# A change to a kernel

A Trainium2 kernel in Tile for eight cores. Each change is traced through the code before it is run; then its result is given, and at the end why.

## The inputs

From the reference program:

~~~python
D_MODEL = 2048
BATCH = 1
SEQ = 256
DEPTH = 1
N_META = 16
HEAD_DIM = 128
Q_BLOCK = 128
ROPE_THETA = 10000.0
EPS = 1e-6
NEG = -1e30
A_HEADS = 8
A_WIDTH = A_HEADS * HEAD_DIM
A_KV_RANK = 512
IDX_HEADS = 16
IDX_DIM = 64
TOPK_MAX = 256
B_HEADS = 8
B_WIDTH = B_HEADS * HEAD_DIM
N_GROUPS = 4
EXPERTS_PER_GROUP = 4
N_EXPERTS = N_GROUPS * EXPERTS_PER_GROUP
TOP_K_IN_GROUP = 2
D_FF_EXPERT = 512
IN_SPLITS = (A_WIDTH, A_KV_RANK, IDX_HEADS * IDX_DIM, IDX_DIM, IDX_HEADS,
             B_WIDTH, B_WIDTH, B_WIDTH, B_HEADS, D_MODEL, D_MODEL)
IN_WIDTH = (A_WIDTH + A_KV_RANK + IDX_HEADS * IDX_DIM + IDX_DIM + IDX_HEADS
            + 3 * B_WIDTH + B_HEADS + 2 * D_MODEL)
kernel_name = 'hybrid_dsa_fox_hier_moe'
_drawn_inputs = setup_float32
def setup_float32(seed: int = 0) -> dict:
    key = jax.random.key(0)
    ks = jax.random.split(key, 24)
    f32 = jnp.float32
    def nrm(k, shape, scale):
        return jax.random.normal(k, shape, f32) * scale
    def gain(k, shape):
        return 1.0 + 0.05 * jax.random.normal(k, shape, f32)
    return {
        'x': nrm(ks[0], (BATCH, SEQ, D_MODEL), 1.0),
        'meta_tokens': nrm(ks[1], (N_META, D_MODEL), 1.0),
        'g_mix': gain(ks[2], (DEPTH, D_MODEL)),
        'w_in': nrm(ks[3], (DEPTH, D_MODEL, IN_WIDTH), D_MODEL ** -0.5),
        'g_kv': gain(ks[4], (DEPTH, A_KV_RANK)),
        'w_kv_up': nrm(ks[5], (DEPTH, A_KV_RANK, 2 * A_WIDTH), A_KV_RANK ** -0.5),
        'g_idx_k': gain(ks[6], (DEPTH, IDX_DIM)),
        'b_f': 3.0 + nrm(ks[7], (DEPTH, B_HEADS), 0.5),
        'w_branch_a': nrm(ks[8], (DEPTH, A_WIDTH, D_MODEL), A_WIDTH ** -0.5),
        'w_branch_b': nrm(ks[9], (DEPTH, B_WIDTH, D_MODEL), B_WIDTH ** -0.5),
        'w_out': nrm(ks[10], (DEPTH, D_MODEL, D_MODEL), D_MODEL ** -0.5),
        'g_ffn': gain(ks[11], (DEPTH, D_MODEL)),
        'w_group': nrm(ks[12], (DEPTH, D_MODEL, N_GROUPS), D_MODEL ** -0.5),
        'b_group': nrm(ks[13], (DEPTH, N_GROUPS), 0.01),
        'w_expert': nrm(ks[14], (DEPTH, D_MODEL, N_EXPERTS), D_MODEL ** -0.5),
        'b_expert': nrm(ks[15], (DEPTH, N_EXPERTS), 0.01),
        'w_gate_e': nrm(ks[16], (DEPTH, N_EXPERTS, D_MODEL, D_FF_EXPERT), D_MODEL ** -0.5),
        'w_up_e': nrm(ks[17], (DEPTH, N_EXPERTS, D_MODEL, D_FF_EXPERT), D_MODEL ** -0.5),
        'w_down_e': nrm(ks[18], (DEPTH, N_EXPERTS, D_FF_EXPERT, D_MODEL), D_FF_EXPERT ** -0.5),
        'g_final': gain(ks[19], (D_MODEL,)),
    }
def setup_float32(seed=0):
    import zlib
    import numpy as np
    out = dict(_drawn_inputs(seed))
    spreads = {}
    factors = {'b_group': 3.516, 'b_expert': 17.9}
    for name, (base, spread) in spreads.items():
        noise = np.random.default_rng([zlib.crc32(name.encode()), seed]).standard_normal(out[name].shape)
        drawn = base * np.exp(spread * noise) if base else spread * noise
        out[name] = __import__('jax').numpy.asarray(drawn.astype(out[name].dtype))
    for name, factor in factors.items():
        out[name] = (out[name] * factor).astype(out[name].dtype)
    return out
def setup_inputs():
    return {k: jnp.asarray(v).astype(jnp.bfloat16) for k, v in setup_float32(0).items()}
~~~

## The kernel

This version passes the check below.

~~~python
import numpy as np
import ml_dtypes
import concourse.bass as bass
from concourse import mybir
BF = mybir.dt.bfloat16
F32 = mybir.dt.float32
ALU = mybir.AluOpType
ACT = mybir.ActivationFunctionType
AX = mybir.AxisListType
GROUPS = [list(range(8))]
EPS = 1e-6
NEG = -1e30
SH = ("core_a", "core_b", "hbm")
T = 272
NB = 512
CAP = 32
def input_shard_spec():
    return {
        "b_f": (None, SH),
        "w_branch_a": (None, None, SH),
        "w_branch_b": (None, None, SH),
        "w_out": (None, None, SH),
        "g_ffn": (None, SH),
        "w_group": (None, SH, None),
        "w_expert": (None, SH, None),
        "w_gate_e": (None, SH, None, None),
        "w_up_e": (None, SH, None, None),
        "w_down_e": (None, SH, None, None),
        "g_final": (SH,),
    }
def _positions():
    return np.concatenate([np.arange(16, 272), np.arange(16)])
def _rope(dim):
    half = dim // 2
    inv = 10000.0 ** (-np.arange(half, dtype=np.float64) / half)
    ang = inv[np.arange(128) % half][:, None] * _positions()[None, :]
    return np.cos(ang), np.sin(ang)
def _rot(dim):
    half = dim // 2
    r = np.zeros((128, 128))
    for m in range(128):
        if m % dim < half:
            r[m + half, m] = -1.0
        else:
            r[m - half, m] = 1.0
    return r
def _pack(packs):
    off, o = {}, 0
    for n, a in packs:
        off[n] = (o, a.shape[1])
        o += a.shape[1]
    return np.concatenate([a for _, a in packs], 1), off
def _tables():
    p = np.arange(128)
    ck, sk = _rope(128)
    ci, si = _rope(64)
    up = (p[:, None] <= p[None, :]).astype(np.float64)
    sel = (p[:, None] % 32 == p[None, :] % 32).astype(np.float64)
    r64 = _rot(64)
    dup = (p[:, None] == (p[None, :] % 64)).astype(np.float64)
    rdup = np.zeros((128, 128))
    rdup[0:64, :] = np.concatenate([r64[0:64, 0:64], r64[0:64, 0:64]], 1)
    kidx = np.tile(np.concatenate([np.arange(256.0), -np.ones(16)])[None], (128, 1))
    c1, o1 = _pack([("r64", r64), ("dup", dup), ("rdup", rdup), ("up", up), ("one", np.ones((128, 128))),
                    ("ci", ci), ("si", si)])
    c2, o2 = _pack([("sel", sel), ("kidx", kidx), ("r128", _rot(128)), ("ck", ck), ("sk", sk)])
    jm = (p[:, None] // 32 == np.arange(4)[None, :]).astype(np.float64)
    cf, of = _pack([
        ("idf", np.eye(128)), ("jm", jm), ("slot", np.where(p % 64 < CAP, p % 64 + 1.0, -1000.0)[:, None]), ("iota", np.tile(np.where(np.arange(64) < CAP, np.arange(1, 65.0), -1000.0)[None], (128, 1))),
        ("pidx", np.stack([p, p + 128.0], 1)),
    ])
    qx = np.stack([32.0 * r + (p % 32) for r in range(8)])[:, :, None]
    b = ml_dtypes.bfloat16
    return np.eye(128).astype(b), c1.astype(b), o1, c2.astype(b), o2, cf.astype(np.float32), of, qx.astype(np.float32)
def kernel(tc, ins, outs):
    nc = tc.nc
    V, S, G, PE = nc.vector, nc.scalar, nc.gpsimd, nc.tensor
    out = outs[0]
    pid = nc.sync.partition_id()
    pidv = V.partition_id()
    idn, c1n, off1, c2n, off2, cfn, foff, qxn = _tables()
    id_d, c1_d, c2_d = nc.inline_tensor(idn, name="idc"), nc.inline_tensor(c1n, name="c1"), nc.inline_tensor(c2n, name="c2")
    cf_d, qx_d = nc.inline_tensor(cfn, name="cf"), nc.inline_tensor(qxn, name="qx")
    TOK = [(128, 0), (128, 128), (16, 256)]
    from contextlib import ExitStack
    with ExitStack() as top:
        top.enter_context(tc.manual_schedule())
        main = top.enter_context(tc.sbuf_pool(name="main", bufs=1))
        psum = top.enter_context(tc.psum_pool(name="psum", bufs=8))
        def ps(shape, dt=F32):
            return psum.tile(shape, dt, name="ps", tag="ps")
        def sb(name, shape, dt=F32, **kw):
            return main.tile(shape, dt, name=name, **kw)
        ID = sb("ID", [128, 128], BF)
        C1 = sb("C1", [128, c1n.shape[1]], BF)
        C2 = sb("C2", [128, c2n.shape[1]], BF)
        CF = sb("CF", [128, cfn.shape[1]])
        def c(n, a=0, b=None):
            t, offs = (C1, off1) if n in off1 else (C2, off2)
            o, w = offs[n]
            return t[:, o + a:o + (w if b is None else b)]
        def f(n):
            o, w = foff[n]
            return CF[:, o:o + w]
        EPSC = sb("EPSC", [128, 1])
        G.memset(EPSC[:], EPS)
        S.preload_act_table_set("natural_log_exp_and_others")
        MH = sb("MH", [128, 2])
        G.memset(MH[:], -0.5)
        def rsqrt(dst, src, tmp, scale=1.0, bias=0.0):
            S.activation(tmp, src, ACT.Ln, scale=scale, bias=bias)
            S.activation(dst, tmp, ACT.Exp, scale=-0.5)
        WU0 = sb("WU0", [128, 16, NB], BF)
        XX = sb("XX", [128, 4096 + 16 * T], BF, tag="wu1")
        KV = sb("KV", [64, 4096 + 16 * T], BF, tag="wg1")
        WB = sb("WB", [128, 2, 8, 256], BF, tag="WB")
        WBA, WBB = WB[:, 0], WB[:, 1]
        WO = sb("WO", [128, 16, 256], BF)
        WR = sb("WR", [128, 2, 20], BF)
        WRf = sb("WRf", [128, 2, 20])
        XO = sb("XO", [128, 2, 256], BF)
        GF = sb("GF", [128, 256], BF)
        GL = sb("GL", [128, 256], BF)
        RB = sb("RB", [128, 20], BF)
        gates = [sb(f"gate{b}", [128, 2, 256], BF) for b in range(2)]
        mB = sb("mB", [128, 2, 256])
        X = XX[:, 0:4096].rearrange("p (t d) -> p t d", t=2)
        xT = XX[:, 4096:].rearrange("p (k t) -> p k t", k=16)
        XM = sb("XM", [128, 2048], BF, tag="wvf")
        fb = sb("fb", [128, 2, 8], BF)
        fbG = sb("fbG", [128, 8, 2, 8], BF)
        wkvu = KV[:, 0:2048].rearrange("p (s c) -> p s c", s=8)
        wkvs = KV[:, 2048:4096].rearrange("p (s c) -> p s c", s=8)
        ckv_all = KV[:, 4096:4096 + 8 * T].rearrange("p (s c) -> p s c", s=8)
        csq = KV[:, 4096 + 8 * T:].rearrange("p (s c) -> p s c", s=8)
        mk = csq[0:32]
        G16 = sb("G16", [25, 128], BF)
        gT = sb("gT", [128, 25])
        bfc = sb("bfc", [128, 1], BF)
        bfcf = sb("bfcf", [128, 1])
        qx = sb("qx", [128, 1])
        win = ins["w_in"][0]
        DEPTH = 4
        SYNC = mybir.DependencyInfo(mybir.DependencyClass.Sync, mybir.DependencyReason.DATA)
        queue = []
        def ld(o, i, eng=None, throttle=True):
            d = (eng or nc.sync).dma_start(out=o, in_=i)
            if throttle and len(queue) >= DEPTH:
                tc.add_manual_dep(d.ins, queue[-DEPTH].ins.name, SYNC, reason="pace loads")
            queue.append(d)
        def wload(tile_ap, cols, step):
            src = cols.rearrange("(k p) c -> p k c", p=128)
            n = src.shape[1]
            for k in range(0, n, step):
                ld(tile_ap[:, k:k + step, :], src[:, k:k + step, :])
        V.memset(G16[:], 0.0)
        G.memset(XM[:], 0.0)
        ld(G16[0:16, :], ins["g_mix"][0].rearrange("(k p) -> k p", p=128), nc.scalar, False)
        ld(G16[16:24, 0:64], ins["g_kv"][0].rearrange("(k p) -> k p", p=64), nc.scalar, False)
        ld(G16[24:25, 0:64], ins["g_idx_k"][:, :], nc.scalar, False)
        ld(ID[:], id_d[:, :], nc.scalar, False)
        for hf in range(2):
            cs = slice(hf * 1024, hf * 1024 + 1024)
            for t in range(2):
                ld(X[:, t, cs], ins["x"][0, t * 128:(t + 1) * 128, cs], None, False)
            if hf == 0:
                ld(XM[0:16, :], ins["meta_tokens"][:, :], None, False)
        wkw = sb("wkw", [128, 16, 80], BF)
        wload(wkw[:], win[:, 2560:2640], 8)
        ld(C1[:], c1_d[:, :])
        ld(CF[:], cf_d[:, :])
        WQ = sb("WQ", [128, 4, 16, 128], BF, tag="wd1")
        wqi, wqa, wqb, wkb = [WQ[:, i] for i in range(4)]
        wload(wqi, win[:, bass.ds(pid * 128 + 1536, 128)], 4)
        ld(fb[:], win[bass.ds(pid * 256, 256), 5712:5720].rearrange("(k p) c -> p k c", p=128))
        wckv = sb("wckv", [128, 16, 64], BF)
        wload(wckv[:], win[:, bass.ds(pid * 64 + 1024, 64)], 8)
        ld(qx[:], qx_d[bass.ds(pid, 1), :, :].rearrange("a p m -> p (a m)"))
        ld(C2[:], c2_d[:, :])
        kvs = ins["w_kv_up"][0].rearrange("(s p) c -> p s c", p=64)
        ld(wkvu[:, :, 0:128], kvs[:, :, bass.ds(pid * 128, 128)])
        ld(wkvu[:, :, 128:256], kvs[:, :, bass.ds(pid * 128 + 1024, 128)])
        wload(wqa, win[:, bass.ds(pid * 128, 128)], 4)
        ld(bfc[:], ins["b_f"][0].partition_broadcast(128))
        wvf = sb("wvf", [128, 16, 129], BF, tag="wvf")
        wload(wvf[:, :, 0:128], win[:, bass.ds(pid * 128 + 4688, 128)], 4)
        wload(wqb, win[:, bass.ds(pid * 128 + 2640, 128)], 4)
        wload(wkb, win[:, bass.ds(pid * 128 + 3664, 128)], 4)
        junk = sb("junk", [128, 2, 2048], BF, tag="wd0")
        warm = sb("warm", [128, 512], BF, tag="nb")
        V.memset(warm[:], 0.0)
        ss, sq = sb("ss", [128, 3]), sb("sq", [128, 2, 3])
        V.memset(sq[:], 0.0)
        fl = sb("fl", [128, 3])
        V.memset(fl[:], 0.0)
        for i in range(9):
            p = ps([128, 512])
            PE.matmul(p[:], warm[:, 0:128], warm[:], start=True, stop=True)
        H = [slice(0, 1024), slice(1024, 2048)]
        def squares(eng, src, a, j):
            o = junk[0:src.shape[0], 0 if eng is S else 1, H[a]]
            if eng is S:
                S.activation(o, src, ACT.Square, accum_out=sq[0:src.shape[0], a, j:j + 1])
            else:
                V.scalar_tensor_tensor(o, src, 1.0, src, op0=ALU.mult, op1=ALU.mult, accum_out=sq[0:src.shape[0], a, j:j + 1])
        squares(S, X[:, 0, H[0]], 0, 0)
        squares(V, X[:, 1, H[0]], 0, 1)
        squares(S, XM[0:16, H[0]], 0, 2)
        G.tensor_copy(XO[:, 0, :], X[:, 0, bass.ds(G.partition_id() * 256, 256)])
        G.tensor_copy(XO[:, 1, :], X[:, 1, bass.ds(G.partition_id() * 256, 256)])
        p = ps([128, 25], BF)
        PE.transpose(p[:], G16[:], ID[0:25, 0:25])
        V.tensor_copy(gT[:], p[:])
        for k in range(16):
            t = ps([128, T], BF)
            for i in range(2):
                PE.transpose(t[:, i * 128:(i + 1) * 128], X[:, i, k * 128:(k + 1) * 128], ID[:])
            PE.matmul(t[:, 256:272], XM[:, k * 128:(k + 1) * 128], ID[:, 0:16], is_transpose=True)
            if k % 2 == 0:
                V.tensor_scalar(xT[:, k, :], t[:], gT[:, k:k + 1], None, op0=ALU.mult)
            else:
                S.activation(xT[:, k, :], t[:], ACT.Copy, scale=gT[:, k:k + 1])
        squares(S, X[:, 0, H[1]], 1, 0)
        squares(V, X[:, 1, H[1]], 1, 1)
        squares(V, XM[0:16, H[1]], 1, 2)
        V.tensor_tensor(ss[:], sq[:, 0, :], sq[:, 1, :], op=ALU.add)
        def project(w, n):
            p = ps([128, n])
            for k in range(16):
                PE.matmul(p[:], w[:, k, :], xT[:, k, 0:n], start=(k == 0), stop=(k == 15))
            return p
        def rope(dst, raw, rot, cos, sin, n, nm):
            p = ps([128, n])
            PE.matmul(p[:], rot, raw[:], start=True, stop=True)
            t1 = sb("t1" + nm, [128, n], BF, tag="t1", bufs=2)
            t2 = sb("t2" + nm, [128, n], BF, tag="t2", bufs=2)
            V.tensor_tensor(t1[:], raw[:], cos, op=ALU.mult)
            V.tensor_tensor(t2[:], p[:], sin, op=ALU.mult)
            V.tensor_tensor(dst[:], t1[:], t2[:], op=ALU.add)
        pk = ps([80, T])
        for k in range(16):
            PE.matmul(pk[:], wkw[:, k, :], xT[:, k, :], start=(k == 0), stop=(k == 15))
        ksq = sb("ksq", [64, T], BF)
        S.activation(ksq[:], pk[0:64, :], ACT.Square, scale=0.125)
        wiT = sb("wiT", [80, 256])
        S.activation(wiT[64:80, :], pk[64:80, 0:256], ACT.Copy)
        p = ps([128, T])
        for i, (n, o) in enumerate(TOK):
            PE.matmul(p[:, o:o + n], ss[0:n, i:i + 1].to_broadcast([n, 128]), f("idf")[0:n, 0:n], start=True, stop=True)
        pm = ps([64, T])
        PE.matmul(pm[:], c("one")[0:64, 0:64], ksq[:], start=True, stop=True)
        msb = sb("msb", [128, T], tag="msb")
        rsb = sb("rsb", [128, T])
        epsb = sb("epsb", [64, T])
        V.tensor_scalar(epsb[:], p[0:64, :], EPS / 2048, EPS * EPS, op0=ALU.mult, op1=ALU.add)
        krs = sb("krs", [64, T], tag="krs")
        V.tensor_tensor(krs[:], pm[:], epsb[:], op=ALU.add)
        rsqrt(krs[:], krs[:], krs[:])
        rsqrt(rsb[:], p[:], msb[:], 1 / 2048, EPSC[:, 0:1])
        rs3 = sb("rs3", [128, 3])
        rsqrt(rs3[:], ss[:], rs3[:], 1 / 2048, EPSC[:, 0:1])
        rsq = sb("rsq", [128, 2])
        mine = sb("mine", [128, T], BF)
        cm = sb("cm", [128, 2, T], BF)
        kin = sb("kin", [64, T], BF)
        V.scalar_tensor_tensor(kin[:], pk[0:64, :], gT[0:64, 24:25], krs[:], op0=ALU.mult, op1=ALU.mult)
        pq = project(wqi, 256)
        p1, p2 = ps([128, T]), ps([128, T])
        PE.matmul(p1[:], c("dup")[0:64, :], kin[:], start=True, stop=True)
        PE.matmul(p2[:], c("rdup")[0:64, :], kin[:], start=True, stop=True)
        kc_i, ks_i, kiR = sb("kc_i", [128, T], BF), sb("ks_i", [128, T], BF), sb("kiR", [128, T], BF)
        V.tensor_tensor(kc_i[:], p1[:], c("ci"), op=ALU.mult)
        V.tensor_tensor(ks_i[:], p2[:], c("si"), op=ALU.mult)
        V.tensor_tensor(kiR[:], kc_i[:], ks_i[:], op=ALU.add)
        qi = sb("qi", [128, 256], BF)
        S.activation(qi[:], pq[:], ACT.Copy)
        q_send = sb("q_send", [128, 256], BF)
        rope(q_send, qi, c("r64"), c("ci", 0, 256), c("si", 0, 256), 256, "qi")
        V.tensor_scalar(rsq[:], rs3[:, 0:2], 128 ** -0.5, None, op0=ALU.mult)
        ckv_send = sb("ckv_send", [64, T], BF)
        p = ps([64, T])
        for k in range(16):
            PE.matmul(p[:], wckv[:, k, :], xT[:, k, :], start=(k == 0), stop=(k == 15))
        V.tensor_tensor(ckv_send[:], p[:], rsb[0:64, :], op=ALU.mult)
        q_all = sb("q_all", [128, 8, 32], BF)
        with tc.collective(replica_groups=GROUPS, shared_outs=[q_all[:], ckv_all, fbG[:]], sems=3) as cc:
            i0 = cc.remote_dma_broadcast_einops(q_all[:], q_send[:].rearrange("p (s q) -> p s q", s=8), remote_sem=cc.sems[0],
                                                rearrange="R p S q -> S p R q")
            i2 = cc.remote_dma_broadcast_einops(fbG[:], fb[:], remote_sem=cc.sems[2], repeat="R p k h -> S p R k h")
            i1 = cc.remote_dma_broadcast_einops(ckv_all, ckv_send[:], remote_sem=cc.sems[1],
                                                repeat="R p f -> S p R f")
            cc.wait_inc(cc.sems[0], i0, acquire=[q_all[:]])
            cc.wait_inc(cc.sems[2], i2, acquire=[fbG[:]])
            cc.wait_inc(cc.sems[1], i1, acquire=[ckv_all])
        wio = sb("wio", [80, 4, 32])
        V.tensor_copy(wio[64:80], wiT[64:80, bass.ds(pidv * 32, 32)].unsqueeze(1).to_broadcast([16, 4, 32]))
        p = ps([128, 16])
        PE.matmul(p[:], wio[64:80].rearrange("p j q -> p (j q)"), f("idf")[64:80, 64:80], start=True, stop=True)
        own = sb("own", [128, 16])
        V.tensor_copy(own[:], p[:])
        prod = sb("prod", [128, 2, 2, 4])
        wsel = sb("wsel", [128, 4])
        for gh in range(2):
            V.tensor_tensor(prod[:, gh], own[:].rearrange("p (gl j gh) -> p gh gl j", gl=2, j=4, gh=2)[:, gh],
                            f("jm").unsqueeze(1).to_broadcast([128, 2, 4]), op=ALU.mult)
        V.tensor_reduce(wsel[:], prod[:].rearrange("p a b j -> p (a b) j"), axis=AX.X, op=ALU.add)
        selw = sb("selw", [128, 4, 128], BF)
        for g in range(4):
            V.tensor_scalar(selw[:, g, :], c("sel"), wsel[:, g:g + 1], None, op0=ALU.mult)
        V.tensor_scalar(mine[:], c("kidx"), qx[:, 0:1], NEG, op0=ALU.is_gt, op1=ALU.mult)
        for r in range(8):
            if r % 2:
                V.tensor_scalar(wkvs[:, r, :], wkvu[:, r, :], gT[0:64, 16 + r:17 + r], None, op0=ALU.mult)
            else:
                S.activation(wkvs[:, r, :], wkvu[:, r, :], ACT.Copy, scale=gT[0:64, 16 + r:17 + r])
        p_s = ps([128, T])
        pg4, rl4 = [], []
        for g in range(4):
            e, gl = g // 2, g % 2
            p = ps([128, T])
            for j in range(4):
                PE.matmul(p[32 * j:32 * j + 32, :], q_all[64 * e:64 * e + 64, gl * 4 + j, :], kiR[64 * e:64 * e + 64, :],
                          start=True, stop=True, tile_position=(64 * e, 32 * j))
            pg4.append(p)
        for g in range(4):
            r = sb("relu", [128, T], BF, bufs=4)
            if g % 2:
                V.tensor_scalar(r[:], pg4[g][:], 0.0, None, op0=ALU.max)
            else:
                S.activation(r[:], pg4[g][:], ACT.Relu)
            rl4.append(r)
        for g in range(4):
            PE.matmul(p_s[:], selw[:, g, :], rl4[g][:], start=(g == 0), stop=(g == 3))
        score = sb("score", [128, T])
        V.tensor_tensor(score[:], p_s[:], mine[:], op=ALU.add)
        pq = project(wqa, 256)
        qa, qaR = sb("qa", [128, 256], BF), sb("qaR", [128, 256], BF)
        S.activation(qa[:], pq[:], ACT.Copy)
        pqr = ps([128, 256])
        PE.matmul(pqr[:], c("r128"), qa[:], start=True, stop=True)
        work = [sb(f"work{i}", [128, T]) for i in range(2)]
        m8 = sb("m8", [128, 9, 8])
        cur = score
        t1q, t2q = sb("t1qa", [128, 256], BF, tag="t1", bufs=2), sb("t2qa", [128, 256], BF, tag="t2", bufs=2)
        for i in range(9):
            V.max(m8[:, i, :], cur[:])
            if i == 3:
                V.tensor_copy(wvf[:, :, 128:129].rearrange("p k o -> p (k o)"),
                              fbG[:].rearrange("p r k h -> p (r k) h")[:, :, bass.ds(pidv, 1)].rearrange("p k o -> p (k o)"))
            if i == 4 or i == 5:
                V.tensor_scalar(cm[:, i - 4, :], c("kidx"), f("pidx")[:, i - 4:i - 3], NEG, op0=ALU.is_gt, op1=ALU.mult)
            if i == 6:
                V.tensor_tensor(t1q[:], qa[:], c("ck", 0, 256), op=ALU.mult)
            if i == 7:
                V.tensor_tensor(qaR[:], t1q[:], t2q[:], op=ALU.add)
            if i < 8:
                V.match_replace(work[i % 2][:], m8[:, i, :], cur[:], -3e38)
                cur = work[i % 2]
            if i == 6:
                V.tensor_tensor(t2q[:], pqr[:], c("sk", 0, 256), op=ALU.mult)
        thr = sb("thr", [128, 1])
        V.tensor_scalar(thr[:], m8[:, 8, 3:4], -1e29, None, op0=ALU.max)
        k_send = sb("k_send", [32, T], BF)
        V.tensor_scalar(k_send[:], score[0:32, :], thr[0:32, 0:1], NEG, op0=ALU.is_lt, op1=ALU.mult)
        S.activation(csq, ckv_all, ACT.Square, scale=512 ** -0.5)
        p = ps([128, T])
        for r in range(8):
            PE.matmul(p[:], c("one")[0:64, :], csq[:, r, :], start=(r == 0), stop=(r == 7))
        p3 = ps([128, 3])
        for i, (n, o) in enumerate(TOK):
            for r in range(8):
                PE.matmul(p3[0:n, i:i + 1], csq[:, r, o:o + n], c("one")[0:64, 0:1], start=(r == 0), stop=(r == 7))
        crs, crs3 = sb("crs", [128, T]), sb("crs3", [128, 3])
        rsqrt(crs[:], p[:], crs[:], 1.0, EPSC[:, 0:1])
        rsqrt(crs3[:, 0:2], p3[:, 0:2], crs3[:, 0:2], 1.0, EPSC[:, 0:1])
        rsqrt(crs3[0:16, 2:3], p3[0:16, 2:3], crs3[0:16, 2:3], 1.0, EPSC[0:16, 0:1])
        pka = ps([128, T])
        for r in range(8):
            PE.matmul(pka[:], wkvs[:, r, 0:128], ckv_all[:, r, :], start=(r == 0), stop=(r == 7))
        va = sb("va", [128, 3, 128], BF)
        for i, (n, o) in enumerate(TOK):
            p = ps([128, 128])
            for r in range(8):
                PE.matmul(p[0:n, :], ckv_all[:, r, o:o + n], wkvs[:, r, 128:256], start=(r == 0), stop=(r == 7))
            S.activation(va[0:n, i, :], p[0:n, :], ACT.Copy, scale=crs3[0:n, i:i + 1])
        ka, kaR = sb("ka", [128, T], BF), sb("kaR", [128, T], BF)
        V.tensor_tensor(ka[:], pka[:], crs[:], op=ALU.mult)
        V.tensor_copy(bfcf[:], bfc[:])
        vb = sb("vb", [128, 3, 128], BF)
        for i, (n, o) in enumerate(TOK):
            p = ps([128, 129])
            for k in range(16):
                PE.matmul(p[0:n, :], xT[:, k, o:o + n], wvf[:, k, :], start=(k == 0), stop=(k == 15))
            S.activation(vb[0:n, i, :], p[0:n, 0:128], ACT.Copy, scale=rs3[0:n, i:i + 1])
            V.tensor_scalar(fl[0:n, i:i + 1], p[0:n, 128:129], rs3[0:n, i:i + 1], bfcf[0:n, 0:1], op0=ALU.mult, op1=ALU.add)
        rope(kaR, ka, c("r128"), c("ck"), c("sk"), T, "ka")
        with tc.collective(replica_groups=GROUPS, shared_outs=[mk], sems=1) as cc:
            i0 = cc.remote_dma_broadcast_einops(mk, k_send[:], remote_sem=cc.sems[0], repeat="R p f -> S p R f")
            cc.wait_inc(cc.sems[0], i0, acquire=[mk])
        fa, lf, lh = sb("fa", [128, 3]), sb("lf", [128, 3]), sb("lh", [128, 2, 3], BF)
        V.scalar_tensor_tensor(fa[:], fl[:], -1.0, fl[:], op0=ALU.mult, op1=ALU.max)
        S.activation(fa[:], fa[:], ACT.Exp, scale=-1.0)
        S.activation(fa[:], fa[:], ACT.Ln, bias=1.0)
        V.scalar_tensor_tensor(lf[:], fl[:], 0.0, fa[:], op0=ALU.min, op1=ALU.subtract)
        V.tensor_copy(lh[:, 0, :], lf[:])
        V.tensor_tensor(lh[:, 1, :], lf[:], lh[:, 0, :], op=ALU.subtract)
        TILES = [[0, 2], [0, 1, 2]]
        def softmax(srcs, scales, nm):
            mx, sm = sb("mx" + nm, [128, 2]), sb("sm" + nm, [128, 2])
            pe = [sb("pe" + nm, [128, T], BF, bufs=2) for t in range(2)]
            for t in range(2):
                V.tensor_reduce(mx[:, t:t + 1], srcs[t], axis=AX.X, op=ALU.max, negate=True)
                if scales is not None:
                    V.tensor_tensor(mx[:, t:t + 1], mx[:, t:t + 1], scales[:, t:t + 1], op=ALU.mult)
                S.activation(pe[t][:], srcs[t], ACT.Exp, bias=mx[:, t:t + 1], scale=1.0 if scales is None else scales[:, t:t + 1],
                             accum_out=sm[:, t:t + 1])
            for t in range(2):
                V.reciprocal(sm[:, t:t + 1], sm[:, t:t + 1])
                V.tensor_scalar(pe[t][:], pe[t][:], sm[:, t:t + 1], None, op0=ALU.mult)
            return pe
        def flip(pe, nm):
            pT = [sb("pT" + nm, [128, 3, 128], BF, bufs=2) for t in range(2)]
            for t in range(2):
                pt = ps([128, 3, 128], BF)
                for i in TILES[t]:
                    n, o = TOK[i]
                    PE.transpose(pt[0:n, i, :], pe[t][:, o:o + n], ID[:])
                V.tensor_copy(pT[t][:, 0:t + 1, :], pt[:, 0:t + 1, :])
                V.tensor_copy(pT[t][0:16, 2, :], pt[0:16, 2, :])
            return pT
        def values(dst, v, pT):
            for t in range(2):
                py = ps([128, 128])
                for a, i in enumerate(TILES[t]):
                    n = TOK[i][0]
                    PE.matmul(py[:], v[0:n, i, :], pT[t][0:n, i, :], start=(a == 0), stop=(i == TILES[t][-1]))
                S.activation(dst[:, t * 128:(t + 1) * 128], py[:], ACT.Copy)
        GAB = sb("GAB", [128, 2, 16, 256], BF, tag="wd0")
        def gate(b, t):
            p = ps([128, 256])
            for k in range(16):
                PE.matmul(p[:], GAB[:, b, k, t * 128:(t + 1) * 128], xT[:, k, 0:256], start=(k == 0), stop=(k == 15))
            gp = sb("gp", [128, 256], bufs=2)
            V.tensor_tensor(gp[:], p[:], rsb[:, 0:256], op=ALU.mult)
            S.activation(gates[b][:, t, :], gp[:], ACT.Tanh, scale=0.5)
        wload(GAB[:, 0], win[:, bass.ds(pid * 256 + 5720, 256)], 4)
        wload(GAB[:, 1], win[:, bass.ds(pid * 256 + 7768, 256)], 4)
        wload(WBA, ins["w_branch_a"][0], 4)
        wload(WBB, ins["w_branch_b"][0], 4)
        wload(WO[:], ins["w_out"][0], 4)
        ld(GF[:], ins["g_ffn"][0].partition_broadcast(128))
        ld(RB[:, 0:4], ins["b_group"][0].partition_broadcast(128))
        ld(RB[:, 4:20], ins["b_expert"][0].partition_broadcast(128))
        ld(WR[:, :, 0:4], ins["w_group"][0].rearrange("(k p) c -> p k c", p=128))
        ld(WR[:, :, 4:20], ins["w_expert"][0].rearrange("(k p) c -> p k c", p=128))
        ld(GL[:], ins["g_final"][:].partition_broadcast(128))
        WG0 = sb("WG0", [128, 16, NB], BF, tag="wg0")
        wload(WG0[:], ins["w_gate_e"][0, 0], 2)
        wload(WU0[:], ins["w_up_e"][0, 0], 2)
        ya_send, yb_send = sb("ya_send", [128, 256], BF), sb("yb_send", [128, 256], BF)
        pA = [ps([128, T]) for t in range(2)]
        for t in range(2):
            PE.matmul(pA[t][:], qaR[:, t * 128:(t + 1) * 128], kaR[:], start=True, stop=False)
            for j in range(4):
                PE.matmul(pA[t][32 * j:32 * j + 32, :], ID[0:32, 0:32], mk[:, 4 * t + j, :], start=False, stop=True, tile_position=(0, 32 * j))
        peA = softmax([a[:] for a in pA], rsq, "A")
        pq = project(wqb, 256)
        qb = sb("qb", [128, 256], BF)
        S.activation(qb[:], pq[:], ACT.Copy)
        pTA = flip(peA, "A")
        values(ya_send, va, pTA)
        pkb = project(wkb, T)
        kb = sb("kb", [128, T], BF)
        V.tensor_tensor(kb[:], pkb[:], rsb[:], op=ALU.mult)
        pc = ps([128, T])
        parts = [(0, 128, [(0, 128, "up"), (2, 16, "one")]), (128, 128, [(0, 128, "one"), (1, 128, "up"), (2, 16, "one")]),
                 (256, 16, [(2, 16, "up")])]
        for o, w, terms in parts:
            terms = [(a, i, n, m) for i, n, m in terms for a in range(2)]
            for x, (a, i, n, m) in enumerate(terms):
                PE.matmul(pc[:, o:o + w], lh[0:n, a, i:i + 1].to_broadcast([n, 128]), c(m)[0:n, 0:w], start=(x == 0), stop=(x == len(terms) - 1))
        nb = sb("nb", [128, 2, T], tag="nb")
        for t in range(2):
            V.tensor_tensor(nb[:, t, :], cm[:, t, :], pc[:], op=ALU.subtract)
        lg = [sb("lg", [128, T], bufs=2) for t in range(2)]
        for t in range(2):
            p = ps([128, T])
            PE.matmul(p[:], qb[:, t * 128:(t + 1) * 128], kb[:], start=True, stop=True)
            V.scalar_tensor_tensor(lg[t][:], p[:], rsq[:, t:t + 1], nb[:, t, :], op0=ALU.mult, op1=ALU.add)
        peB = softmax([a[:] for a in lg], None, "B")
        gate(0, 0)
        pTB = flip(peB, "B")
        values(yb_send, vb, pTB)
        gate(0, 1)
        ybG = sb("ybG", [128, 8, 256], BF, tag="tybG")
        yaG = sb("yaG", [128, 8, 256], BF, tag="tyaG")
        with tc.collective(replica_groups=GROUPS, shared_outs=[yaG[:], ybG[:]], sems=2) as cc:
            i0 = cc.remote_dma_broadcast_einops(yaG[:], ya_send[:], remote_sem=cc.sems[0], repeat="R p f -> S p R f")
            i1 = cc.remote_dma_broadcast_einops(ybG[:], yb_send[:], remote_sem=cc.sems[1], repeat="R p f -> S p R f")
            cc.wait_inc(cc.sems[0], i0, acquire=[yaG[:]])
            cc.wait_inc(cc.sems[1], i1, acquire=[ybG[:]])
        gate(1, 0)
        gate(1, 1)
        mG = sb("mG", [128, 8, 2, 256], BF, tag="wd0")
        m_send = sb("m_send", [128, 2, 256], BF)
        mA = sb("mA", [128, 2, 256], tag="nb")
        for t in range(2):
            p = ps([128, 256])
            for h in range(8):
                PE.matmul(p[:], WBA[:, h, t * 128:(t + 1) * 128], yaG[:, h, :], start=(h == 0), stop=(h == 7))
            V.scalar_tensor_tensor(mA[:, t, :], gates[0][:, t, :], 1.0, p[:], op0=ALU.add, op1=ALU.mult)
        for t in range(2):
            p = ps([128, 256])
            for h in range(8):
                PE.matmul(p[:], WBB[:, h, t * 128:(t + 1) * 128], ybG[:, h, :], start=(h == 0), stop=(h == 7))
            V.scalar_tensor_tensor(mB[:, t, :], gates[1][:, t, :], 1.0, p[:], op0=ALU.add, op1=ALU.mult)
            V.tensor_tensor(m_send[:, t, :], mA[:, t, :], mB[:, t, :], op=ALU.add)
        WG1 = sb("WG1", [128, 16, NB], BF, tag="wg1")
        WU1 = sb("WU1", [128, 16, NB], BF, tag="wu1")
        WG, WU = [WG0, WG1], [WU0, WU1]
        wload(WG1[:], ins["w_gate_e"][0, 1], 2)
        wload(WU1[:], ins["w_up_e"][0, 1], 2)
        WD1 = sb("WD1", [128, 4, 2048], BF, tag="wd1")
        wds = [ins["w_down_e"][0, e].rearrange("(k p) c -> p k c", p=128) for e in range(2)]
        for k in range(4):
            for n in range(2):
                ld(WD1[:, k, n * 1024:(n + 1) * 1024], wds[1][:, k, n * 1024:(n + 1) * 1024])
        with tc.collective(replica_groups=GROUPS, shared_outs=[mG[:]], sems=2) as cc:
            for t in range(2):
                i0 = cc.remote_dma_broadcast_einops(mG[:, :, t, :], m_send[:, t, :], remote_sem=cc.sems[t], repeat="R p q -> S p R q")
            for t in range(2):
                cc.wait_inc(cc.sems[t], i0, acquire=[mG[:, :, t, :]])
        h_own = main.tile([128, 2, 256], F32, name="h_own")
        u = main.tile([128, 2, 256], F32, name="u")
        u_send = main.tile([128, 2, 256], BF, name="u_send")
        rl_send = main.tile([128, 2, 21], F32, name="rl_send")
        hsq = main.tile([128, 256], F32, name="hsq", tag="krs")
        V.tensor_copy(WRf[:], WR[:])
        uT = main.tile([128, 2, 256], F32, name="uT", tag="wckv")
        uG = main.tile([128, 8, 2, 256], BF, name="uG", tag="WO")
        rlG = main.tile([128, 8, 42], F32, name="rlG")
        po = [ps([128, 256]) for t in range(2)]
        for a in range(2):
            for t in range(2):
                for r in range(8):
                    PE.matmul(po[t][:], mG[:, r, a, t * 128:(t + 1) * 128], WO[:, 2 * r + a, :], start=(a == 0 and r == 0), stop=(a == 1 and r == 7))
        WD0 = main.tile([128, 4, 2048], BF, name="WD0", tag="wd0")
        WD = [WD0, WD1]
        for k in range(4):
            for n in range(2):
                ld(WD0[:, k, n * 1024:(n + 1) * 1024], wds[0][:, k, n * 1024:(n + 1) * 1024])
        for t in range(2):
            V.scalar_tensor_tensor(h_own[:, t, :], po[t][:], 0.5, XO[:, t, :], op0=ALU.mult, op1=ALU.add)
            V.tensor_tensor(u[:, t, :], h_own[:, t, :], GF[:], op=ALU.mult)
            S.activation(hsq[:], h_own[:, t, :], ACT.Square, accum_out=rl_send[:, t, 20:21])
            pu = ps([128, 2, 128])
            for d in range(2):
                PE.transpose(pu[:, d, :], u[:, t, d * 128:(d + 1) * 128], f("idf"))
            V.tensor_copy(uT[:, :, t * 128:(t + 1) * 128], pu[:])
            p = ps([128, 20])
            for d in range(2):
                PE.matmul(p[:], uT[:, d, t * 128:(t + 1) * 128], WRf[:, d, :], start=(d == 0), stop=(d == 1))
            V.tensor_copy(rl_send[:, t, 0:20], p[:])
            S.activation(u_send[:, t, :], u[:, t, :], ACT.Copy)
        with tc.collective(replica_groups=GROUPS, shared_outs=[uG[:], rlG[:]], sems=2) as cc:
            i1 = cc.remote_dma_broadcast_einops(rlG[:], rl_send[:].rearrange("p t c -> p (t c)"), remote_sem=cc.sems[1],
                                                repeat="R p f -> S p R f")
            i0 = cc.remote_dma_broadcast_einops(uG[:], u_send[:], remote_sem=cc.sems[0], repeat="R p t q -> S p R t q")
            cc.wait_inc(cc.sems[1], i1, acquire=[rlG[:]])
            rl = main.tile([128, 2, 21], F32, name="rl")
            V.tensor_reduce(rl[:].rearrange("p t c -> p (t c)"), rlG[:].rearrange("p r c -> p c r"), axis=AX.X, op=ALU.add)
            rs2 = main.tile([128, 2], F32, name="rs2")
            V.tensor_scalar(rs2[:], rl[:, :, 20], 1 / 2048, EPS, op0=ALU.mult, op1=ALU.add)
            G.tensor_tensor(rs2[:], rs2[:], MH[:], op=ALU.pow)
            cc.wait_inc(cc.sems[0], i0, acquire=[uG[:]])
        lgt = main.tile([128, 2, 20], F32, name="lgt")
        for t in range(2):
            V.scalar_tensor_tensor(lgt[:, t, :], rl[:, t, 0:20], rs2[:, t:t + 1], RB[:], op0=ALU.mult, op1=ALU.add)
        gm = main.tile([128, 2], F32, name="gm")
        V.tensor_reduce(gm[:], lgt[:, :, 0:4], axis=AX.X, op=ALU.max)
        gd = main.tile([128, 2, 4], F32, name="gd")
        V.tensor_tensor(gd[:], lgt[:, :, 0:4], gm[:].unsqueeze(2).to_broadcast([128, 2, 4]), op=ALU.subtract)
        gneg = main.tile([128, 2, 4], F32, name="gneg")
        V.tensor_scalar(gneg[:], gd[:], 0.0, NEG, op0=ALU.is_lt, op1=ALU.mult)
        em = main.tile([128, 2, 16], F32, name="em")
        e8 = main.tile([128, 2, 8], F32, name="e8")
        mskb = main.tile([128, 2, 16], BF, name="mskb")
        ew = main.tile([128, 2, 16], F32, name="ew")
        den = main.tile([128, 2], F32, name="den")
        V.tensor_tensor(em[:].rearrange("p t (g e) -> p (t g) e", g=4), lgt[:, :, 4:20].rearrange("p t (g e) -> p t g e", g=4),
                        gneg[:].rearrange("p t g -> p (t g)").unsqueeze(2).to_broadcast([128, 8, 4]), op=ALU.add)
        for t in range(2):
            V.max(e8[:, t, :], em[:, t, :])
        V.tensor_tensor(mskb[:], em[:], e8[:, :, 1:2].to_broadcast([128, 2, 16]), op=ALU.is_ge)
        vv = main.tile([128, 2, 16], F32, name="vv")
        for t in range(2):
            p = ps([128, 16])
            if t == 1:
                PE.matmul(p[:], c("one"), mskb[:, 0, :], start=True, stop=False)
            PE.matmul(p[:], c("up", 0, 128), mskb[:, t, :], start=(t == 0), stop=True)
            V.tensor_tensor(vv[:, t, :], p[:], mskb[:, t, :], op=ALU.mult)
        pn = ps([128, 16])
        for t in range(2):
            PE.matmul(pn[:], c("one"), mskb[:, t, :], start=(t == 0), stop=(t == 1))
        vo = main.tile([128, 2, 2], F32, name="vo")
        V.tensor_copy(vo[:], vv[:, :, bass.ds(pidv * 2, 2)])
        D = main.tile([128, 2, 2, 64], BF, name="D")
        for t in range(2):
            for e in range(2):
                V.tensor_scalar(D[:, t, e, :], f("iota"), vo[:, t, e:e + 1], rs2[:, t:t + 1], op0=ALU.is_equal, op1=ALU.mult)
        xg = main.tile([128, 16, 128], BF, name="xg", tag="tyaG")
        for b in range(4):
            p = ps([128, 4, 128])
            for i in range(4):
                k = b * 4 + i
                for t in range(2):
                    PE.matmul(p[:, i, :], uG[:, k // 2, t, (k % 2) * 128:(k % 2) * 128 + 128], D[:, t].rearrange("p e s -> p (e s)"),
                              start=(t == 0), stop=(t == 1))
            if b % 2:
                V.tensor_copy(xg[:, b * 4:b * 4 + 4, :], p[:])
            else:
                S.activation(xg[:, b * 4:b * 4 + 4, :], p[:], ACT.Copy)
        fullest = main.tile([128, 1], mybir.dt.int32, name="fullest")
        V.tensor_reduce(fullest[:], pn[:], axis=AX.X, op=ALU.max)
        ge = main.tile([128, 2, 4], F32, name="ge")
        S.activation(ge[:], gd[:], ACT.Exp)
        gs = main.tile([128, 2], F32, name="gs")
        V.tensor_reduce(gs[:], ge[:], axis=AX.X, op=ALU.add)
        V.tensor_tensor(ew[:], em[:], e8[:, :, 0:1].to_broadcast([128, 2, 16]), op=ALU.subtract)
        S.activation(ew[:], ew[:], ACT.Exp)
        V.tensor_tensor(ew[:], ew[:], mskb[:], op=ALU.mult)
        V.tensor_reduce(den[:], ew[:], axis=AX.X, op=ALU.add)
        V.tensor_tensor(den[:], den[:], gs[:], op=ALU.mult)
        V.reciprocal(den[:], den[:])
        gt = main.tile([128, 2, 16], BF, name="gt")
        for t in range(2):
            V.tensor_scalar(gt[:, t, :], ew[:, t, :], den[:, t:t + 1], 0.5, op0=ALU.mult, op1=ALU.mult)
        GR = main.tile([128, 8, 256], BF, name="GR", tag="tybG")
        mx16 = main.tile([128, 2, 2, 16, 64], BF, name="mx16", tag="WB")
        for i, src, eng in ((0, mskb, G), (1, gt, V)):
            eng.tensor_copy(mx16[:, i].rearrange("p t e s -> p (t e) s"),
                          src[:].rearrange("p t e -> p (t e)").unsqueeze(2).to_broadcast([128, 32, 64]))
        py = [ps([128, 512]) for _ in range(4)]
        act = [main.tile([128, 4, 64], BF, name=f"act{e}") for e in range(2)]
        for e in range(2):
            pg, pu2 = ps([128, 4, 64]), ps([128, 4, 64])
            for w, p in ((WG[e], pg), (WU[e], pu2)):
                for ft in range(4):
                    for k in range(16):
                        PE.matmul(p[:, ft, :], w[:, k, ft * 128:(ft + 1) * 128], xg[:, k, e * 64:(e + 1) * 64],
                                  start=(k == 0), stop=(k == 15))
            th = main.tile([128, 4, 64], F32, name="th", tag="lg", bufs=2)
            S.activation(th[:], pg[:], ACT.Tanh, scale=0.5)
            V.scalar_tensor_tensor(th[:], th[:], 1.0, pg[:], op0=ALU.add, op1=ALU.mult)
            V.tensor_tensor(act[e][:], th[:], pu2[:], op=ALU.mult)
        mx8 = mx16[:].rearrange("p i t (r e) s -> p i t r (e s)", e=2)
        for r in range(8):
            mr, gr = [mx8[:, 0, t, r] for t in range(2)], [mx8[:, 1, t, r] for t in range(2)]
            p1, p2 = ps([128, 256]), ps([128, 256])
            PE.matmul(p1[:], mr[0], c("up", 0, 256), start=True, stop=False)
            PE.matmul(p1[:, 128:256], mr[1], c("up", 0, 128), start=False, stop=True)
            for t in range(2):
                PE.matmul(p2[:, t * 128:(t + 1) * 128], gr[t], ID[:], start=True, stop=True)
            g2 = main.tile([128, 256], F32, name="g2", tag="gp", bufs=2)
            S.activation(g2[:], p2[:], ACT.Copy)
            V.scalar_tensor_tensor(GR[:, r, :], p1[:], f("slot"), g2[:], op0=ALU.is_equal, op1=ALU.mult)
        ys = main.tile([128, 8, 256], BF, name="ys", tag="wvf")
        for e in (1, 0):
            for ft in range(4):
                for n in range(4):
                    PE.matmul(py[n][64 * e:64 * e + 64, :], act[e][:, ft, :], WD[e][:, ft, n * 512:(n + 1) * 512],
                              start=(ft == 0), stop=(ft == 3), tile_position=(0, 64 * e))
        for n in range(4):
            dst = ys[:, 2 * n:2 * n + 2, :].rearrange("p s c -> p (s c)")
            if n % 2:
                V.tensor_copy(dst, py[n][:])
            else:
                S.activation(dst, py[n][:], ACT.Copy)
        for i in range(11):
            p = ps([128, 512])
            PE.matmul(p[:], WD0[:, 0, 0:128], WD0[:, 0, 0:512], start=True, stop=True)
        yR = main.tile([128, 8, 256], BF, name="yR")
        with tc.collective(replica_groups=GROUPS, shared_outs=[yR[:]], sems=1) as cc:
            i0 = cc.remote_dma_broadcast_einops(yR[:], ys[:], remote_sem=cc.sems[0], rearrange="R p S c -> S p R c")
            cc.wait_inc(cc.sems[0], i0, acquire=[yR[:]])
        def further(off):
            vo2 = main.tile([128, 2, 2], F32, name="vo2", bufs=1)
            V.tensor_scalar(vo2[:], vo[:], -float(off), None, op0=ALU.add)
            D2 = main.tile([128, 2, 2, 64], BF, name="D2", tag="D2")
            for t in range(2):
                for e in range(2):
                    V.tensor_scalar(D2[:, t, e, :], f("iota"), vo2[:, t, e:e + 1], rs2[:, t:t + 1], op0=ALU.is_equal, op1=ALU.mult)
            xg2 = main.tile([128, 16, 128], BF, name="xg2", tag="tyaG")
            for b in range(4):
                p = ps([128, 4, 128])
                for i in range(4):
                    k = b * 4 + i
                    for t in range(2):
                        PE.matmul(p[:, i, :], uG[:, k // 2, t, (k % 2) * 128:(k % 2) * 128 + 128], D2[:, t].rearrange("p e s -> p (e s)"),
                                  start=(t == 0), stop=(t == 1))
                V.tensor_copy(xg2[:, b * 4:b * 4 + 4, :], p[:])
            a2 = [main.tile([128, 4, 64], BF, name=f"a2{e}") for e in range(2)]
            for e in range(2):
                pg, pu2 = ps([128, 4, 64]), ps([128, 4, 64])
                for w, p in ((WG[e], pg), (WU[e], pu2)):
                    for ft in range(4):
                        for k in range(16):
                            PE.matmul(p[:, ft, :], w[:, k, ft * 128:(ft + 1) * 128], xg2[:, k, e * 64:(e + 1) * 64],
                                      start=(k == 0), stop=(k == 15))
                th = main.tile([128, 4, 64], F32, name="th", tag="lg", bufs=2)
                S.activation(th[:], pg[:], ACT.Tanh, scale=0.5)
                V.scalar_tensor_tensor(th[:], th[:], 1.0, pg[:], op0=ALU.add, op1=ALU.mult)
                V.tensor_tensor(a2[e][:], th[:], pu2[:], op=ALU.mult)
            ys2 = main.tile([128, 8, 256], BF, name="ys2", tag="wvf")
            for n in range(4):
                p = ps([128, 512])
                for e in range(2):
                    for ft in range(4):
                        PE.matmul(p[64 * e:64 * e + 64, :], a2[e][:, ft, :], WD[e][:, ft, n * 512:(n + 1) * 512],
                                  start=(ft == 0), stop=(ft == 3), tile_position=(0, 64 * e))
                V.tensor_copy(ys2[:, 2 * n:2 * n + 2, :].rearrange("p s c -> p (s c)"), p[:])
            yR2 = main.tile([128, 8, 256], BF, name="yR2", tag="tyaG")
            with tc.collective(replica_groups=GROUPS, shared_outs=[yR2[:]], sems=1) as cc:
                i0 = cc.remote_dma_broadcast_einops(yR2[:], ys2[:], remote_sem=cc.sems[0], rearrange="R p S c -> S p R c")
                cc.wait_inc(cc.sems[0], i0, acquire=[yR2[:]])
            sl2 = main.tile([128, 1], F32, name="sl2")
            V.tensor_scalar(sl2[:], f("slot"), float(off), None, op0=ALU.add)
            ph = [ps([128, 256]) for t in range(2)]
            for r in range(8):
                p1, p2 = ps([128, 256]), ps([128, 256])
                PE.matmul(p1[:], mx8[:, 0, 0, r], c("up", 0, 256), start=True, stop=False)
                PE.matmul(p1[:, 128:256], mx8[:, 0, 1, r], c("up", 0, 128), start=False, stop=True)
                for t in range(2):
                    PE.matmul(p2[:, t * 128:(t + 1) * 128], mx8[:, 1, t, r], ID[:], start=True, stop=True)
                g2 = main.tile([128, 256], F32, name="g2", tag="gp", bufs=2)
                V.tensor_copy(g2[:], p2[:])
                gr2 = main.tile([128, 256], BF, name="gr2", tag="gr2")
                V.scalar_tensor_tensor(gr2[:], p1[:], sl2[:, 0:1], g2[:], op0=ALU.is_equal, op1=ALU.mult)
                for t in range(2):
                    PE.matmul(ph[t][:], gr2[:, t * 128:(t + 1) * 128], yR2[:, r, :], start=(r == 0), stop=(r == 7))
            for t in range(2):
                V.tensor_tensor(h_own[:, t, :], h_own[:, t, :], ph[t][:], op=ALU.add)
        most = nc.values_load(fullest[0:1, 0:1], min_val=0, max_val=256)
        with tc.If(most > CAP):
            for off in range(CAP, 256, CAP):
                further(off)
        o_send = main.tile([128, 2, 256], BF, name="o_send")
        hf = main.tile([128, 2, 256], F32, name="hf", tag="u")
        OO = main.tile([128, 2, 8, 256], BF, name="OO", tag="wg0")
        s_send = main.tile([128, 2], F32, name="s_send")
        sG = main.tile([128, 2, 8], F32, name="sG")
        of = main.tile([128, 2, 8, 256], BF, name="of", tag="wg1")
        sf = main.tile([128, 2], F32, name="sf")
        for t in range(2):
            p = ps([128, 256])
            for r in range(8):
                PE.matmul(p[:], GR[:, r, t * 128:(t + 1) * 128], yR[:, r, :], start=(r == 0), stop=(r == 7))
            V.tensor_tensor(hf[:, t, :], p[:], h_own[:, t, :], op=ALU.add)
            S.activation(hsq[:], hf[:, t, :], ACT.Square, accum_out=s_send[:, t:t + 1])
            V.tensor_tensor(o_send[:, t, :], hf[:, t, :], GL[:], op=ALU.mult)
        with tc.collective(replica_groups=GROUPS, shared_outs=[OO[:], sG[:]], sems=4) as cc:
            for t in range(2):
                i1 = cc.remote_dma_broadcast_einops(sG[:, t], s_send[:, t:t + 1], remote_sem=cc.sems[2 + t], repeat="R p q -> S p (R q)")
                i0 = cc.remote_dma_broadcast_einops(OO[:, t], o_send[:, t, :], remote_sem=cc.sems[t], repeat="R p q -> S p R q")
            for t in range(2):
                cc.wait_inc(cc.sems[2 + t], i1, acquire=[sG[:, t]])
                V.tensor_reduce(sf[:, t:t + 1], sG[:, t], axis=AX.X, op=ALU.add)
                V.tensor_scalar(sf[:, t:t + 1], sf[:, t:t + 1], 1 / 2048, EPS, op0=ALU.mult, op1=ALU.add)
                G.tensor_tensor(sf[:, t:t + 1], sf[:, t:t + 1], MH[:, 0:1], op=ALU.pow)
                cc.wait_inc(cc.sems[t], i0, acquire=[OO[:, t]])
        for t in range(2):
            for q in range(2):
                cs = slice(q * 4, q * 4 + 4)
                if q == 0:
                    V.tensor_scalar(of[:, t, cs], OO[:, t, cs, :], sf[:, t:t + 1], None, op0=ALU.mult)
                else:
                    S.activation(of[:, t, cs], OO[:, t, cs, :], ACT.Copy, scale=sf[:, t:t + 1])
                (nc.sync if q == 0 else nc.scalar).dma_start(
                    out=out[0, t * 128:(t + 1) * 128, q * 1024:(q + 1) * 1024], in_=of[:, t, cs].rearrange("p r c -> p (r c)"))
~~~

## The check

Each version is built for the chip and then run in the instruction-level simulator with its race detector on. The run must end, and the outputs must be finite and agree with the reference within bounds. A version can fail by a data race, a semaphore race, a deadlock, NaN or inf, wrong values, a read of memory that it has not written, or a refusal by the build. The simulator fills memory that was never written with NaN and refuses most reads of bytes that still belong to an earlier tile. Tile gives a tile its slot at its first write; tiles of one tag take their slots in the order in which the code first writes them, while other ready work may be reordered; a deadlock over slots is found when the kernel is built.

## Change 1, to the kernel above

~~~diff
--- before.py
+++ after.py
@@ -670,26 +670,14 @@
                 for n in range(4):
                     PE.matmul(py[n][64 * e:64 * e + 64, :], act[e][:, ft, :], WD[e][:, ft, n * 512:(n + 1) * 512],
                               start=(ft == 0), stop=(ft == 3), tile_position=(0, 64 * e))
-        for n in range(4):
-            dst = ys[:, 2 * n:2 * n + 2, :].rearrange("p s c -> p (s c)")
-            if n % 2:
-                V.tensor_copy(dst, py[n][:])
-            else:
-                S.activation(dst, py[n][:], ACT.Copy)
-        for i in range(11):
-            p = ps([128, 512])
-            PE.matmul(p[:], WD0[:, 0, 0:128], WD0[:, 0, 0:512], start=True, stop=True)
-        yR = main.tile([128, 8, 256], BF, name="yR")
-        with tc.collective(replica_groups=GROUPS, shared_outs=[yR[:]], sems=1) as cc:
-            i0 = cc.remote_dma_broadcast_einops(yR[:], ys[:], remote_sem=cc.sems[0], rearrange="R p S c -> S p R c")
-            cc.wait_inc(cc.sems[0], i0, acquire=[yR[:]])
-        def further(off):
-            vo2 = main.tile([128, 2, 2], F32, name="vo2", bufs=1)
-            V.tensor_scalar(vo2[:], vo[:], -float(off), None, op0=ALU.add)
+        sl2 = main.tile([128, 1], F32, name="sl2")
+        def further():
+            V.tensor_scalar(vo[:], vo[:], -float(CAP), None, op0=ALU.add)
+            V.tensor_scalar(sl2[:], sl2[:], float(CAP), None, op0=ALU.add)
             D2 = main.tile([128, 2, 2, 64], BF, name="D2", tag="D2")
             for t in range(2):
                 for e in range(2):
-                    V.tensor_scalar(D2[:, t, e, :], f("iota"), vo2[:, t, e:e + 1], rs2[:, t:t + 1], op0=ALU.is_equal, op1=ALU.mult)
+                    V.tensor_scalar(D2[:, t, e, :], f("iota"), vo[:, t, e:e + 1], rs2[:, t:t + 1], op0=ALU.is_equal, op1=ALU.mult)
             xg2 = main.tile([128, 16, 128], BF, name="xg2", tag="tyaG")
             for b in range(4):
                 p = ps([128, 4, 128])
@@ -723,8 +711,6 @@
             with tc.collective(replica_groups=GROUPS, shared_outs=[yR2[:]], sems=1) as cc:
                 i0 = cc.remote_dma_broadcast_einops(yR2[:], ys2[:], remote_sem=cc.sems[0], rearrange="R p S c -> S p R c")
                 cc.wait_inc(cc.sems[0], i0, acquire=[yR2[:]])
-            sl2 = main.tile([128, 1], F32, name="sl2")
-            V.tensor_scalar(sl2[:], f("slot"), float(off), None, op0=ALU.add)
             ph = [ps([128, 256]) for t in range(2)]
             for r in range(8):
                 p1, p2 = ps([128, 256]), ps([128, 256])
@@ -742,8 +728,22 @@
                 V.tensor_tensor(h_own[:, t, :], h_own[:, t, :], ph[t][:], op=ALU.add)
         most = nc.values_load(fullest[0:1, 0:1], min_val=0, max_val=256)
         with tc.If(most > CAP):
-            for off in range(CAP, 256, CAP):
-                further(off)
+            V.tensor_copy(sl2[:], f("slot"))
+            with tc.For_i(0, 256 // CAP - 1):
+                further()
+        for n in range(4):
+            dst = ys[:, 2 * n:2 * n + 2, :].rearrange("p s c -> p (s c)")
+            if n % 2:
+                V.tensor_copy(dst, py[n][:])
+            else:
+                S.activation(dst, py[n][:], ACT.Copy)
+        for i in range(11):
+            p = ps([128, 512])
+            PE.matmul(p[:], WD0[:, 0, 0:128], WD0[:, 0, 0:512], start=True, stop=True)
+        yR = main.tile([128, 8, 256], BF, name="yR")
+        with tc.collective(replica_groups=GROUPS, shared_outs=[yR[:]], sems=1) as cc:
+            i0 = cc.remote_dma_broadcast_einops(yR[:], ys[:], remote_sem=cc.sems[0], rearrange="R p S c -> S p R c")
+            cc.wait_inc(cc.sems[0], i0, acquire=[yR[:]])
         o_send = main.tile([128, 2, 256], BF, name="o_send")
         hf = main.tile([128, 2, 256], F32, name="hf", tag="u")
         OO = main.tile([128, 2, 8, 256], BF, name="OO", tag="wg0")
~~~

### Trace

1. The diff, in order.
 - Hunk 1a: the four copies `py[n]` → `ys`, the 11 filler matmuls and the `yR` collective leave their place before the branch.
 - Hunk 1b: `sl2` is now created outside `further`. `further()` loses `off` and `vo2`; it lowers `vo` and raises `sl2` in place by 32, and `D2` compares against `vo`.
 - Hunk 2: the per-call `sl2` and its `off` sum go.
 - Hunk 3: the seven unrolled calls become `V.tensor_copy(sl2[:], f("slot"))` and `with tc.For_i(0, 256 // CAP - 1)`. The removed block stands after the `If`.
 - Touched: PSUM tag `ps` (8 slots), SBUF tags `wvf`, `tyaG`, `sl2`, and the one semaphore of the collective inside the branch.

2. Is the branch taken at all? Each of 256 tokens picks two of 16 experts, so the mean load is 512/16 = 32 = `CAP`. The largest load equals 32 only if every expert gets exactly 32. `most > CAP` is therefore practically certain, and the loop body really runs. `fullest` comes from `pn`, the ones-matrix sum over masks that all cores derive from the same gathered `rlG`, so the eight cores agree on entering.

3. Trip count and offsets. The old range is 32, 64, …, 224, seven calls. `256 // 32 - 1` = 7 trips.
 - Trip 1: `vo` becomes vo−32 and `sl2` becomes slot+32, the old off=32.
 - Trip 4: −128 and +128, as in the old fourth call.
 - Trip 7: −224 and +224.
 The idle code −1000 in `iota` cannot match a `vo` of at least −224. In `sl2` it becomes at most −776, against counts `p1` that are never negative. All values are small integers in fp32, so the running updates are exact.

4. Does anyone need the old `vo`? `D`, the first-pass selector, reads `vo[:, t, e:e + 1]` before the branch in code order, and no line after the branch reads `vo`. The in-place write trails the reads on the same VectorE queue, and Tile tracks the read-write pair. `sl2` is written by `V.tensor_copy(sl2[:], f("slot"))` before the loop reads it, inside the same branch, and nothing outside reads it. Operands are [128,2,2] and [128,1] fp32 in SBUF with immediates, legal for VectorE.

5. PSUM slots. `py` now stays live through the whole branch: four of eight slots, one bank each. Body needs are as follows.
 - `xg2` stage: one `p` per b, each emptied by `V.tensor_copy(xg2...)`; four slots suffice.
 - Expert stage: `pg`, `pu2` per e, freed by the `th` and `a2` operations; two per expert, four for both.
 - Down stage: one `p` per n, copied to `ys2`.
 - Combine stage: `ph[0]`, `ph[1]` plus `p1`, `p2` makes four. Total 4 + 4 = 8, an exact fit.
 For r=1, `p1` and `p2` wait for r=0's pair, which `V.tensor_copy(g2[:], p2[:])` and the `gr2` line empty without needing r=1. No cycle there.

6. Would a strict ring of slots break this? With a ring, the fifth new tile after `py` would want a slot of `py[0]`, which is read only after the loop. The old body settles it: `ph` stayed live while p1 and p2 of r=1..7, fourteen tiles, were first written. A ring of eight would have come round onto `ph`. That body was built, so slots come from whichever are free, and four free ones serve.

7. Are `py` contents safe meanwhile? Their groups end with `stop=(ft == 3)` before the branch. The Trainium skill's PSUM page says a `first_mm` matmul clears accumulate bits, not data, over its own bank. The body's tiles sit in other banks, so `py` reads back intact.

8. SBUF tags. `ys` has tag `wvf`, and `ys2` shares it. `ys` is now first written after the loop, and a slot is given at first write, so the order is wvf, ys2, ys. `wvf`'s last read is the `vb` projection. `ys2` ends when its DMA ends. Under the old order `ys` had to finish sending before `ys2`; now it is the reverse, with no circular wait. `tyaG`: `xg` → `xg2` → `yR2` in each trip; `xg`'s readers are the gate and up matmuls before the loop. `D2`, `gr2`, `a2*`, `th` and `g2` are written anew each trip. `WG0`, `WU*`, `WD*` and `mx16` stay live; `OO` (tag `wg0`) and `of` (tag `wg1`) come later. Space does not grow: `vo2` goes.

9. Moved reads. `ys` is written in all eight 256-column groups by n=0..3 before the `yR` broadcast; `yR` is acquired before the final `GR` matmuls. `h_own` is changed in the loop and read after it in `hf`. The waits that left with the block were the acquire of `yR` and the drain of `py`; neither guarded anything in the body. The fillers use `WD0`, still live.

10. The collective inside a run-time loop. Trip i+1 reuses the same `cc.sems[0]` and the same `yR2` slot. Can a fast core's trip i+1 data meet a slow core's wait for trip i? Each core must get all eight parts of trip i before it finishes that trip. A core still waiting for its data has not signalled `yR2` ready again, if the collective keeps a ready handshake before sending. A second question is the back edge: its drain, barrier and semaphore reset are local to one core, while a peer could be a trip ahead and signal early. How the collective's counts and ready signals are kept over a back edge is not printed, and the Trainium skill does not say. This place cannot be closed by a printed line, nor shown to fail.

11. `For_i` is called with two arguments; whether the step defaults to 1 is also not printed. A build refusal there would be immediate, but no line shows it.

12. Weighing. Arithmetic, slots, tags and moved reads all hold; PSUM fits exactly at eight. The riskiest new access is the remote write into `yR2` repeated under one semaphore on each trip. Its local ordering rests on `cc.wait_inc(cc.sems[0], i0, acquire=[yR2[:]])`, with the cross-core part unseen. If it failed, a semaphore race would be the likeliest form, ahead of a hang or a refusal. No printed line leads to a fault, so the forecast is that the version passes, with limited confidence.

Verdict before the run: it passes the check (chance of passing: 56 in 100).

### Result

The version deadlocked.

~~~text
concourse.bass_interp.DeadlockException: Deadlock detected!
Tile ps_1648 (needed by I-1626, BassTileConditionalBlock from kernel.py::730) is waiting for a slot of tag 'ps' (without tag= or offset=, a tile's tag is its name) of pool 'psum' (bufs=8); only 4 of that tag's slots are held (by ps_1232, ps_1233, ps_1234, ps_1235), but this control-flow block can't start until as many are free as its body uses.
If the tiles on a line above must be live at the same time, raise bufs= for their tag or give some of them another tag.
Core 0, ins I-2104, InstActivation from kernel.py::739 deadlocked waiting for instruction I-1968, InstTensorCopy from kernel.py::709 to start in instruction I-2104
Core 0, ins I-2104, InstActivation from kernel.py::739 deadlocked waiting for instruction I-1626, BassTileConditionalBlock from kernel.py::730 to start in instruction I-2104
Core 0, ins I-2105, InstTensorCopy from kernel.py::737 deadlocked waiting for instruction I-1968, InstTensorCopy from kernel.py::709 to start in instruction I-2105
Core 0, ins I-2105, InstTensorCopy from kernel.py::737 deadlocked waiting for instruction I-1626, BassTileConditionalBlock from kernel.py::730 to start in instruction I-2105
Core 0, ins I-2106, InstActivation from kernel.py::739 deadlocked waiting for instruction I-2104, InstActivation from kernel.py::739 to start in instruction I-2106
Core 0, ins I-2106, InstActivation from kernel.py::739 deadlocked waiting for instruction I-1968, InstTensorCopy from kernel.py::709 to start in instruction I-2106
Core 0, ins I-2107, InstTensorCopy from kernel.py::737 deadlocked waiting for instruction I-1968, InstTensorCopy from kernel.py::709 to start in instruction I-2107
Core 0, ins I-2107, InstTensorCopy from kernel.py::737 deadlocked waiting for instruction I-2105, InstTensorCopy from kernel.py::737 to start in instruction I-2107
[cut]
~~~

## Trying a fix

The message says that the conditional block waits for a slot of tag 'ps', whose eight slots include four held by ps_1232 to ps_1235. These are likely the four `py` tiles. The change moved their readers, the `ys` copies, behind the `If`, so they need the block to finish, while the block cannot start until as many slots are free as its body uses. The body can fill all eight over its stages, so four free ones do not serve. The rest of the message is cut. A repair can empty `py` before the branch. Moving only the copies hides a second cycle: `ys` would hold tag `wvf`, which `ys2` needs, until the later send. Tag `yR` has the same 4096 bytes and stays unused until after the loop, so `ys2` can use it and the send keeps its new place.

~~~diff
--- before.py
+++ after.py
@@ -671,4 +671,10 @@
                     PE.matmul(py[n][64 * e:64 * e + 64, :], act[e][:, ft, :], WD[e][:, ft, n * 512:(n + 1) * 512],
                               start=(ft == 0), stop=(ft == 3), tile_position=(0, 64 * e))
+        for n in range(4):
+            dst = ys[:, 2 * n:2 * n + 2, :].rearrange("p s c -> p (s c)")
+            if n % 2:
+                V.tensor_copy(dst, py[n][:])
+            else:
+                S.activation(dst, py[n][:], ACT.Copy)
         sl2 = main.tile([128, 1], F32, name="sl2")
         def further():
@@ -700,5 +706,5 @@
                 V.scalar_tensor_tensor(th[:], th[:], 1.0, pg[:], op0=ALU.add, op1=ALU.mult)
                 V.tensor_tensor(a2[e][:], th[:], pu2[:], op=ALU.mult)
-            ys2 = main.tile([128, 8, 256], BF, name="ys2", tag="wvf")
+            ys2 = main.tile([128, 8, 256], BF, name="ys2", tag="yR")
             for n in range(4):
                 p = ps([128, 512])
@@ -732,10 +738,4 @@
             with tc.For_i(0, 256 // CAP - 1):
                 further()
-        for n in range(4):
-            dst = ys[:, 2 * n:2 * n + 2, :].rearrange("p s c -> p (s c)")
-            if n % 2:
-                V.tensor_copy(dst, py[n][:])
-            else:
-                S.activation(dst, py[n][:], ACT.Copy)
         for i in range(11):
             p = ps([128, 512])
~~~

The copies release all four `py` slots before the block, which then finds eight free, as before the change. `ys` keeps `wvf` through the branch; `ys2` and later `yR` take turns in one slot of 4096 bytes, so the SBUF total does not grow. The `yR` writes must wait for the last `ys2` send, as for other reused shared tiles. The larger risk is the first fault's cover: the collective repeated in `For_i` has not run yet and may race across cores. Chance of passing: 58 in 100.

The patched version passed the check.

The run confirms the drain of `py` before the `If`, together with `ys2` in the slot of `yR`; it does not test either hunk alone, and the patched version was not run on a chip. The patch cures the fault for the check. It gives up the late place of the copies. The loop and the late send of `ys` stay.

## Why change 1 failed

The rule that decides comes from the message: a control-flow block starts only when as many slots of a tag, here `ps`, are free as its whole body uses for the tiles it first writes. Four free slots were not enough, so the body counts for more than four; the exact number is not printed.

The try before the run does not show why the copies stayed behind the block. The message has them wait for the copy into `ys2` as well as for the block. One likely tie is tag `wvf`, in which `ys2` was now written first and `ys` after it. Before the change, the copies and the send of `ys` both stood ahead of the `If`, so `py` held nothing at the block's entry and `ys` could give up its slot.

On a chip. The build stops while the instructions are being ordered, so no program exists and nothing reaches a chip.

The trace in hindsight. Step 5 went wrong: "Total 4 + 4 = 8, an exact fit." It noticed that `py` stays live, but counted the least number of live tiles at each stage, as if the body could take slots one by one. The block is admitted as one unit. Step 6 made the same leap in "four free ones serve": the old body had been built with `py` already drained, so it showed nothing about four slots.

Step 8 is false in "the reverse, with no circular wait". The writers of `ys` are the only readers of `py`, and the message has them wait for the copy into `ys2`, which stands inside the branch; the order `ys2`, then `ys` in tag `wvf` is the likely reason. Step 9's "neither guarded anything in the body" is also false: the drain of `py` released four slots for it. Following `py[n]` to its last reader, past `with tc.If(most > CAP)`, would have shown this.

Step 12 repeats these errors in "slots, tags and moved reads all hold" and in "PSUM fits exactly at eight". Its "No printed line leads to a fault" falls with them, since the places of `py`, its copies and the `If` were all in the diff.

The doubts of steps 10 and 11 also apply to the patched version, which keeps the collective inside the two-argument `For_i`; neither led to a failure of the check there.

To carry over. When a change moves the last readers of tiles past an `If` whose body uses the same tag, count the tag's slots held at its entry against the whole body's use, and check whether anything makes those readers wait for the block, such as a tag shared with a tile written inside it.
